# A change to a kernel

A Trainium2 kernel in raw Bass. Each change is traced through the code before it is run; then its result is given, and at the end why.

## The inputs

From the reference program:

~~~python
D_MODEL = 1024
BATCH = 1
SEQ = 128
DEPTH = 2
DEC_BATCH = 1
DEC_SEQ = 256
PAST_LEN = 128
GRID_W = 64
N_BRANCH = 4
BRANCH_W = D_MODEL // 4
POOL_GROUPS = 4
POOL_GC = BRANCH_W // POOL_GROUPS
POOL_WINDOWS = (2, 4, 8, 16)
DA_HEADS = 4
DA_HD = BRANCH_W // DA_HEADS
DA_D = DA_HD // 2
FT_GROUPS = 4
FT_GC = BRANCH_W // FT_GROUPS
MLA_HEADS = 4
MLA_NOPE = 64
MLA_ROPE = 32
MLA_V = 64
MLA_QK = MLA_NOPE + MLA_ROPE
Q_LORA = 192
KV_LORA = 128
FFN_HIDDEN = 2816
CONV_W = 3
ROPE_BASE = 10000.0
EPS = 1e-6
Q_BLOCK = 128
GATE_COLS = N_BRANCH * D_MODEL
POOL_COLS = BRANCH_W
DA_COLS = 3 * DA_HEADS * DA_HD
FT_COLS = BRANCH_W
MLA_COLS = Q_LORA + KV_LORA + MLA_ROPE
IN_COLS = GATE_COLS + POOL_COLS + DA_COLS + FT_COLS + MLA_COLS
IN_SPLITS = [GATE_COLS, GATE_COLS + POOL_COLS, GATE_COLS + POOL_COLS + DA_COLS,
             GATE_COLS + POOL_COLS + DA_COLS + FT_COLS]
kernel_name = 'hybrid_diffusion_prefix_trunk_step'
~~~

The reference program's inputs, by name, type and shape:

~~~text
x_prompt: float32 [1, 128, 1024]
x_sample: float32 [1, 256, 1024]
c: float32 [1, 1024]
c_ctx: float32 [1024]
cache_diff_k: float32 [1, 2, 128, 4, 64]
cache_diff_v: float32 [1, 2, 128, 4, 64]
cache_mla_ckv: float32 [1, 2, 128, 128]
cache_mla_krope: float32 [1, 2, 128, 32]
w_ada: float32 [2, 1024, 6144]
b_ada: float32 [2, 6144]
g_norm1: float32 [2, 1024]
g_norm2: float32 [2, 1024]
w_in: float32 [2, 1024, 5728]
pool_w: float32 [2, 4, 64, 64]
pool_scale: float32 [2, 256]
diff_qnorm: float32 [2, 32]
diff_knorm: float32 [2, 32]
diff_lambda: float32 [2, 4, 32]
diff_subln: float32 [2, 64]
mla_qa_norm: float32 [2, 192]
w_uq: float32 [2, 192, 384]
mla_kv_norm: float32 [2, 128]
w_ukv: float32 [2, 128, 512]
mla_qnorm: float32 [2, 96]
mla_knorm: float32 [2, 96]
w_branch: float32 [2, 4, 256, 1024]
w_out: float32 [2, 1024, 1024]
w_up: float32 [2, 1024, 5632]
conv_w: float32 [2, 3, 5632]
conv_b: float32 [2, 5632]
w_down: float32 [2, 2816, 1024]
~~~

## The kernel

This version passes the check below. Parts that the changes do not touch are left out, as marked.

~~~python
import math
from contextlib import ExitStack
import concourse.bass as bass
from concourse import mybir
F32 = mybir.dt.float32
F32R = mybir.dt.float32r
ACT = mybir.ActivationFunctionType
ALU = mybir.AluOpType
AX = mybir.AxisListType.X
P = 128
D = 1024
KD = D // P
DEPTH = 2
CTX, LAT, PAST = 128, 256, 128
L0 = CTX
TOK = CTX + LAT
GRID_W = 64
HEADS = 4
HD = 64
DAD = 32
QKW = 96
NOPE, ROPE, VW = 64, 32, 64
QL, KVL = 192, 128
FFN = 2816
FB = FFN // P
EPS = 1e-6
WINDOWS = (2, 4, 8, 16)
UNIT = KD * P
SLOTS = 4
U_MIX, U_GATE, U_BR, U_OUT, U_UP, U_DN = 13, 32, 8, 8, 2 * FB, 3 * KD
G0 = U_MIX
B0 = G0 + U_GATE
# ... lines 33 to 38 left out
HEAD = 16
# ... lines 40 to 62 stand in the diff
SINGLE = (16, 17)
UQ_BANK, UK_BANK = (3, 2, 6, 7), (2, 6, 7, 4)
FOURIER_BANK, POOL_BANK = (5, 2, 6), (3, 7)
STEPS = 24
MIX = ["xa0", "xa1", "q0", "q1", "k0", "k1", "xc0", "xc1", "v0", "v1", "cq", "ckv", "cqr"]
PJ = {n: i for i, n in enumerate(("xa0", "xa1", "xc0", "xc1", "q0", "q1", "k0", "k1", "cq", "ckv", "cqr"))}
SPLIT_ORDER = (0, 1, 4, 5, 2, 3, 6, 7)
SQUARES = 5
# ... lines 71 to 73 left out
SUM_BANK = (4, 3)
# ... lines 75 to 86 left out
SQUARED = ("q0", "q1", "k0", "k1", "cq", "ckv", "cqr")
# ... lines 88 to 98 left out
HALVES = HALF_C + HALF_L
# ... lines 100 to 110 left out
        self.eng, self.sem, self.n = eng, sem, 0
# ... lines 112 to 114 left out
    def wait(self, but=0):
        self.eng.wait_ge(self.sem, self.n - but)
def program(nc, stream, start_w, ada_w, ada_rows, start_ada, params, caches, consts, time_consts, x_in, cond,
            y_out, k_out, v_out, ckv_out, krope_out):
    ctx = ExitStack()
    with ctx:
        def tile(name, width, offset, dt=F32, parts=P):
            offset = -(-offset // 32) * 32
            return nc.alloc_sbuf_tensor_at(name, [parts, width], dt, offset=offset), offset + 4 * width
        def sem(name):
            return ctx.enter_context(nc.semaphore(name))
        def blocks(t, width=TOK):
            return t[:, :].rearrange("p (k t) -> p k t", t=width)
# ... lines 128 to 130 left out
        late_t, _ = tile("gated_late", KD * TOK, o)
# ... lines 132 to 140 left out
        ada, ada_at = [], o
# ... lines 142 to 147 left out
        wide_t, o = tile("wide", KD * TOK, o)
# ... lines 149 to 155 left out
        bias_t, o = tile("bias_next", KD * 3, o)
# ... lines 157 to 167 left out
        prep_end = o
# ... lines 169 to 180 stand in the diff
        lamp_t = tile("lam_prod", 2 * DAD, o)[0]
# ... lines 182 to 184 left out
        brh_t, o = tile("branch_hi", 6 * TOK, att, F32R)
        brl_t, _ = tile("branch_lo", 8 * TOK, first_at, F32R)
        mhi_t, o = tile("merged_hi", KD * TOK, o, F32R)
        mlo_t, o = tile("merged_lo", KD * TOK, o, F32R)
# ... lines 189 to 194 left out
        headb_t, _ = tile("ada_head_b", HOLE_LOW * UNIT, alo_at)
        spread_t, spread_end = tile("cond_spread", 2 * D, heada_end)
        prod_t, prod_end = tile("row_products", D, spread_end)
# ... lines 198 to 203 left out
        for end in (rs_at, val_at):
# ... lines 205 to 217 left out
            start_ada_buf.append(t)
# ... lines 219 to 225 stand in the diff
        val, vm = blocks(val_t, HEADS * HD), blocks(vm_t, HEADS * VW)
        conds = blocks(conds_t, STRIP)
# ... lines 228 to 233 stand in the diff
        gated = [wide[:, 0:4, :], wide[:, 4:8, :], late[:, 0:4, :], late[:, 4:8, :]]
        msum = blocks(ms_t)
        branch_hi = [brh[:, SPLIT_ORDER.index(b)] if b < 6 else ahi[:, b] for b in range(8)]
# ... lines 237 to 245 left out
        waves = [rs_t[:, 2 * b * HALVES:2 * (b + 1) * HALVES].rearrange("p (q c) -> p q c", q=2) for b in range(2)]
# ... lines 247 to 254 left out
        def pc(name, a=0, b=None, p0=0, p1=P):
            lo, hi = PCOL[name]
            return par[p0:p1, lo + a:(hi if b is None else lo + b)]
# ... lines 258 to 266 left out
        def row_spread(g):
            return cn[strip(g), CCOL["ident"][0] + 32 * g:CCOL["ident"][0] + 32 * g + 1].to_broadcast([32, QKW])
        bank = [ctx.enter_context(nc.psum_tensor(f"bank{i}", [P, 512], F32)) for i in range(8)]
# ... lines 270 to 276 stand in the diff
        cond_turned = sem("cond_turned")
        rows_read, spread_stored, spread_loaded = sem("rows_read"), sem("spread_stored"), sem("spread_loaded")
# ... lines 279 to 289 left out
        hi_ready, lo_ready, unit_done, ada_done = sem("hi_ready"), sem("lo_ready"), sem("unit_done"), sem("ada_done")
# ... lines 291 to 294 left out
        mod_read = sem("mod_read")
# ... lines 296 to 298 left out
        da_normed, ckv_normed, da_roped = sem("da_normed"), sem("ckv_normed"), sem("da_roped")
# ... lines 300 to 304 left out
        vm_done, vm_out, mla_roped = sem("vm_done"), sem("vm_out"), sem("mla_roped")
        pooled = sem("pooled")
        fourier_read, fourier_out = sem("fourier_read"), sem("fourier_out")
        tm1_done, tm1_out, tm2_done, tm2_out = sem("tm1_done"), sem("tm1_out"), sem("tm2_done"), sem("tm2_out")
# ... lines 309 to 311 left out
        subsq, subss, subrs, sub_out = sem("sub_sq"), sem("sub_ss"), sem("sub_rstd"), sem("sub_out")
        br_hi, br_lo = sem("branch_hi"), sem("branch_lo")
# ... lines 314 to 318 left out
        FROM = 1
# ... lines 320 to 329 stand in the diff
                             ).then_inc(norm_ada_loaded[n // 4], 16)
            def load_hole_ada(n):
                c = HOLE_ADA + n
# ... lines 333 to 342 stand in the diff
                c0, c1 = h * KD // 2 * TOK, (h + 1) * KD // 2 * TOK
                sp.dma_start(x_t[:, c0:c1], x_in[:, c0:c1]).then_inc(x_loaded[h], 16)
            sp.dma_start(par[:, 0:HEAD_PARAMS], params[0:1, :, 0:HEAD_PARAMS].rearrange("a p n -> (a p) n")
                         ).then_inc(head_par_loaded, 16)
            for j in range(KD):
                if j >= START_ADA:
                    sp.wait_ge(ada_done, 2 * (j - START_ADA + 1))
# ... lines 350 to 353 left out
            for l in range(DEPTH):
# ... lines 355 to 361 left out
                def load_params(c0, c1, done):
                    sp.dma_start(par[:, c0:c1], params[l:l + 1, :, c0:c1].rearrange("a p n -> (a p) n")).then_inc(done, 16)
# ... lines 364 to 367 left out
                sp.dma_start(ca[:, :], caches[l:l + 1, :, :].rearrange("a p n -> (a p) n")).then_inc(par_loaded, 16)
# ... lines 369 to 401 stand in the diff
                for u in range(O0 + SLOTS, P0 + SLOTS):
                    load_unit(u)
# ... lines 404 to 413 stand in the diff
                for i in range(U_UP // SLOTS):
# ... lines 415 to 421 stand in the diff
                                     ).then_inc(head_par_loaded, 16)
                if l < DEPTH - 1:
                    for n, u in enumerate(range(D0 + SLOTS, UNITS + SLOTS)):
                        load_unit(u)
                        if n == 1:
                            sp.wait_ge(mlp_lo, FROM + 1 + (l + 1) * FB)
# ... lines 428 to 434 stand in the diff
            for k0, k1 in ((0, 6), (6, 7), (7, 8)):
                sp.wait_ge(x2_ready, FROM + (DEPTH - 1) * KD + k1)
                sp.dma_start(y_out[:, k0 * TOK:k1 * TOK], x_t[:, k0 * TOK:k1 * TOK]).then_inc(y_stored, 16)
            sp.wait_ge(y_stored, 48)
            sp.wait_ge(stored, 16 * 4 * DEPTH)
        @block.gpsimd
        def _(pool):
            nc.gpsimd.memset(small[:, 0:1], EPS).then_inc(eps_ready, 1)
            own = Links(pool, pool_own)
            for l in range(DEPTH):
                def sum_squares(n):
                    at = (l * 2 + n - 1) * SQUARES
# ... lines 447 to 490 left out
                pool.dma_start(ckv_out[l:l + 1, :, :].rearrange("a p n -> (a p) n"),
                               pj[:, PJ["ckv"], 0:CTX]).then_inc(stored, 16)
                for i, (rows, w) in enumerate(((dn, win_b), (up, win_a))):
                    for c, t, n in pieces:
                        G.tensor_tensor(zz[rows, 0:2, t:t + n], w[rows, :, c:c + n], src[rows, :, t:t + n], ALU.subtract
                                        ).then_inc(pooled, 1)
                    pool.wait_ge(pooled, l * 4 + 2 * i + 2)
# ... lines 498 to 504 stand in the diff
                                                ).then_inc(fourier_out, 1)
                        nc.gpsimd.tensor_tensor(out[:, t + n - 1:t + h:-1], even[:, c + 1:c + h], odd[:, c + 1:c + h], ALU.subtract
# ... lines 507 to 517 left out
        def _(act):
            def A(out, in_, func, **kw):
                return nc.scalar.activation(out, in_, func, **kw)
# ... lines 521 to 534 left out
            for l in range(DEPTH):
                def split(u, i=0):
                    n = l * UNITS + i * SLOTS + u - SKIP
                    s = n % SLOTS
                    act.wait_ge(raw_loaded[s], 16 * (n // SLOTS + 1))
                    if n >= SLOTS:
                        act.wait_ge(unit_done, FROM + SKIP + n - SLOTS + 1)
                    A(whi[s][:, :], raw[s][:, :], ACT.Copy).then_inc(hi_ready, 1)
# ... lines 543 to 636 left out
                A(vm[:, 2:4, :], bank[3][:, :].rearrange("p (t c) -> p t c", t=2), ACT.Copy).then_inc(vm_out, 1)
# ... lines 638 to 640 left out
                split(G0 + 9)
                for t in range(3):
                    act.wait_ge(tm1_done, l * 3 + 1 + t)
# ... lines 644 to 650 stand in the diff
                    A(waves[b], bank[4 + b][:, :].rearrange("p (q c) -> p q c", q=2)[:, :, 0:HALVES], ACT.Copy).then_inc(fourier_read, 1)
                tanhs()
                def turn_out(i):
                    act.wait_ge(turned, l * STEPS + i + 1)
                    act.wait_ge(av_done, FROM + l * STEPS // 2 + i // 2)
                    n = P if (i // 4) % 3 == 0 else 3 * P
# ... lines 657 to 663 stand in the diff
                    maps = 2 if i < 12 else 1
# ... lines 665 to 667 left out
                    for m in range(maps):
                        ins = A(exps[:, i % 2, m, 0:n], bank[score_bank(i, m)][:, 0:n], ACT.Exp,
                                scale=DAD ** -0.5 if i < 12 else QKW ** -0.5,
                                bias=small[:, c + 2 + m:c + 3 + m], accum_out=small[:, c + 4 + m:c + 5 + m])
# ... lines 672 to 681 left out
                    if i < PREP_GATES:
                        act.wait_ge(gate_ready, l * U_GATE + i + 1)
                        A(gates[i], gates[i], ACT.Tanh, scale=0.5)
                    if i == 16:
                        logs()
# ... lines 687 to 696 stand in the diff
                act.wait_ge(unit_done, FROM + l * UNITS + B0)
# ... lines 698 to 756 left out
        def _(dve):
# ... lines 758 to 774 left out
            for h in range(2):
                dve.wait_ge(x_loaded[h], 16)
                xs = x[:, 4 * h + 2:4 * h + 4, :]
                V.tensor_tensor(wide[:, 4 * h + 2:4 * h + 4, :], xs, xs, ALU.mult).then_inc(start_sq_dve, 1)
                dve.wait_ge(start_sq_dve, h + 1)
                dve.wait_ge(start_sq_act, h + 1)
# ... lines 781 to 786 stand in the diff
                    s = n % SLOTS
                    dve.wait_ge(hi_ready, n + 1)
                    V.tensor_tensor(wlo[s][:, :], raw[s][:, :], whi[s][:, :].bitcast(F32), ALU.subtract).then_inc(lo_ready, 1)
                def low(out, full, high):
                    return V.tensor_tensor(out, full, high.bitcast(F32), ALU.subtract)
                def modulation(at, q):
                    b, c0 = mod_bank(at, q)
                    k0, t0 = 8 * CHUNK[q], LAT if q == 4 else 0
                    dve.wait_ge(ada_done, ADA_AT[at, q, KD - 1] + 1)
                    own.wait()
                    V.transpose(rt_t[:, t0:t0 + KD * STRIP], bank[b][:, c0:c0 + KD * STRIP]).then_inc(mod_read, 1)
                    dve.wait_ge(mod_read, FROM + READ_AT[at, q] + 1)
                    ins = V.tensor_tensor(mod[:, k0:k0 + KD, :], turned_mod[:, t0 // STRIP:t0 // STRIP + KD, 0:2],
                                          pc("b_ada", k0, k0 + KD).unsqueeze(2).to_broadcast([P, KD, 2]), ALU.add)
                    if q == 5:
# ... lines 802 to 826 stand in the diff
                def scales(out, k0, gain):
                    own.wait()
                    own(V.scalar_tensor_tensor(out, mod[:, k0:k0 + KD, :], 1.0,
                                               pc(gain).unsqueeze(2).to_broadcast([P, KD, 2]), ALU.add, ALU.mult))
                def norm(n):
                    scale, shift = (sc1, mod[:, 0:8, :]) if n == 0 else (sc2, mod[:, 24:32, :])
# ... lines 833 to 891 left out
                def lambdas():
# ... lines 893 to 896 left out
                    own.wait()
# ... lines 898 to 900 left out
                    own.wait()
# ... lines 902 to 908 stand in the diff
                        for i, (name, gain) in enumerate((("q0", "qn"), ("q1", "qn"), ("k0", "kn"), ("k1", "kn"))):
                            dve.wait_ge(da_spread, l * 4 + i + 1)
                            r = pj[:, PJ[name], :]
                            V.scalar_tensor_tensor(r, r, pc(gain), bank[2 + i][:, 0:TOK], ALU.mult, ALU.mult).then_inc(da_normed, 1)
                    if u == U_MIX - 1:
                        for i, (n0, n1) in enumerate((("q0", "q1"), ("k0", "k1"))):
                            dve.wait_ge(da_normed, l * 4 + 2 * i + 2)
                            dve.wait_ge(da_roped, FROM + l * 2 + i)
# ... lines 917 to 919 left out
                            own.wait()
                            own(V.tensor_tensor(tmp, tmp, cc("sin").unsqueeze(1).to_broadcast([P, 2, LAT]), ALU.mult))
# ... lines 922 to 931 stand in the diff
                dve.wait_ge(prs, l * 3 + 3)
                r = pj[:, PJ["cq"], :]
                own(V.scalar_tensor_tensor(r, r, pc("qa_a"), rs_t[:, 4 * TOK:5 * TOK], ALU.mult, ALU.mult))
                own.wait()
# ... lines 936 to 944 stand in the diff
                src = ca[NOPE:QKW, HC - PAST:HC].unsqueeze(1).to_broadcast([ROPE, HEADS, PAST])
                V.tensor_copy(kmp[NOPE:QKW, :, :], src).then_inc(kr_copied, 1)
                dve.wait_ge(uk_done, l * 5 + 1)
# ... lines 948 to 954 stand in the diff
                for h in range(HEADS):
# ... lines 956 to 962 stand in the diff
# ... lines 963 to 966 left out
                    dve.wait_ge(mla_roped, FROM + l * 4 + i)
                    tmp = rt_t[NOPE:QKW, :].rearrange("p (b t) -> p b t", b=2)
                    own(V.stream_shuffle(tmp, xs, ROTATE))
                    own.wait()
                    own(V.tensor_tensor(tmp, tmp, cc("sin", NOPE, QKW).unsqueeze(1).to_broadcast([ROPE, 2, LAT]), ALU.mult))
# ... lines 972 to 978 stand in the diff
                                           ALU.mult, ALU.mult).then_inc(uk_normed, 1)
                dve.wait_ge(ukrs, (l + 1) * 2)
# ... lines 981 to 998 stand in the diff
# ... lines 999 to 1002 left out
                    own.wait()
                    V.tensor_scalar(small[:, c + 2:c + 2 + maps], small[:, c:c + maps],
                                    -(DAD if i < 12 else QKW) ** -0.5, None, ALU.mult).then_inc(nm_ready, 1)
                for i in range(STEPS):
# ... lines 1007 to 1025 left out
                    if maps == 2:
                        own(V.tensor_tensor(ri[:, 1:2], ri[:, 1:2], NEGLAM, ALU.mult))
                        own(V.tensor_scalar(a0, a0, ri[:, 0:1], None, ALU.mult))
                        own.wait()
                        V.scalar_tensor_tensor(a0, exps[:, i % 2, 1, 0:n], ri[:, 1:2], a0, ALU.mult, ALU.add).then_inc(probs_ready, 1)
                    else:
                        V.tensor_scalar(a0, a0, ri[:, 0:1], None, ALU.mult).then_inc(probs_ready, 1)
                    if i == 18:
# ... lines 1034 to 1048 stand in the diff
                                           ALU.mult, ALU.subtract).then_inc(mrg_lo, 1)
# ... lines 1050 to 1077 left out
                for d in range(KD):
                    dve.wait_ge(unit_done, FROM + l * UNITS + O0 + d + 1)
                    residual(d, OUT_BANK[d % 4], 16, x1_ready)
# ... lines 1081 to 1087 stand in the diff
                modulation(l, 5)
                for i in range(FB // 2):
                    for j in range(2):
# ... lines 1091 to 1109 left out
                        own.wait()
                        dve.wait_ge(conv_v, FROM + p + 2)
                        V.scalar_tensor_tensor(f[:, 3, :], f[:, 2, :], 0.5, f[:, 1, :], ALU.mult, ALU.mult).then_inc(mlp_full, 1)
                        split(u + 4, i)
                        dve.wait_ge(mlp_hi, p + 1)
# ... lines 1115 to 1143 stand in the diff
            T = nc.tensor
            def modulate(w, c):
                at, q, k = ADA_ORDER[c]
                b, c0 = mod_bank(at, q)
                n = 2 * P
                for strip in range(4):
                    p0 = STRIP * strip
# ... lines 1151 to 1164 stand in the diff
                    if n % 4 == 0:
                        pe.wait_ge(norm_ada_loaded[n // 4], 64 * (l + 1))
                    modulate(norm_ada[n], NORM_ADA[l] + n)
            def hole_units():
                pe.wait_ge(mod_read, FROM + READ_AT[1, 3])
# ... lines 1170 to 1174 left out
            for l in range(DEPTH):
# ... lines 1176 to 1277 left out
                for u in range(3 if l else SKIP, U_MIX):
                    if MIX[u] == "v0":
                        values(u)
                    elif MIX[u] in PJ:
# ... lines 1282 to 1291 left out
                                         start=True, stop=True).then_inc(da_spread, 1)
# ... lines 1293 to 1301 stand in the diff
                    if g < 2:
                        pe.wait_ge(mix_out, (l + 1) * U_MIX - 1 + g)
                    else:
# ... lines 1305 to 1311 stand in the diff
                T.matmul(bank[6][:, 0:TOK], cc("ones", 0, NOPE), wide[0:NOPE, 6, :], start=False, stop=True).then_inc(pss, 1)
# ... lines 1313 to 1448 left out
                for i in range(STEPS):
# ... lines 1450 to 1468 left out
                    if i == 16:
                        pe.wait_ge(subsq, l + 1)
                        for b in range(2):
                            T.matmul(bank[(6, 3)[b]][:, 0:TOK], cc("ones64"), wide[:, b, :], start=True, stop=True).then_inc(subss, 1)
# ... lines 1473 to 1482 stand in the diff
                    if use >= 7:
                        pe.wait_ge(gated_ready, FROM + l * KD * 4 + use - 6)
                    else:
# ... lines 1486 to 1488 left out
                                            (av_out, FROM + (l + 1) * 6))[use]
# ... lines 1490 to 1496 stand in the diff
                        unit_ready(B0 + d)
                    branch(d, n)
                    if (d, n) == (0, 0):
# ... lines 1500 to 1505 stand in the diff
                group(O0, OUT_BANK[0:3], MH, ML, lambda k: pe.wait_ge(mrg_lo, l * KD + k + 1), lag=2)
                pe.wait_ge(gated_ready, FROM + (l + 1) * KD * 4)
                for d in range(3, KD):
                    unit_ready(O0 + d)
                    if d >= SLOTS:
                        pe.wait_ge(x1_ready, FROM + l * KD + d - SLOTS + 1)
# ... lines 1512 to 1552 left out
        rows = fn((t // GRID_W).astype(f)[None, :] * inv[:, None])
# ... lines 1554 to 1571 left out
def kernel(**inputs):
# ... lines 1573 to 1581 left out
    ada = np.zeros((len(ADA_ORDER), P, UNIT), f)
    par = np.zeros((DEPTH, P, PW), f)
    cache = np.zeros((DEPTH, P, HC), f)
    for l in range(DEPTH):
# ... lines 1586 to 1588 left out
        last = np.zeros((D, P), f)
# ... lines 1590 to 1606 left out
        for c, (at, q, k) in enumerate(ADA_ORDER):
# ... lines 1608 to 1637 left out
        cache[l, :, 0:256] = w["cache_diff_k"][0, l].reshape(PAST, 2, P).transpose(2, 1, 0).reshape(P, 256)
# ... lines 1639 to 1646 stand in the diff
    x_in = np.zeros((P, KD, TOK), f)
    x_in[:, :, 0:CTX] = w["x_prompt"][0].reshape(CTX, KD, P).transpose(2, 1, 0)
# ... lines 1649 to 1668 left out
    return tuple(np.ascontiguousarray(a) for a in (y_prompt, y_sample, k, v, ckv, kr))
~~~

## The check

Each version is built for the chip and then run in the instruction-level simulator with its race detector on. The run must end, and the outputs must be finite and agree with the reference within bounds. A version can fail by a data race, a semaphore race, a deadlock, NaN or inf, wrong values, a read of memory that it has not written, or a refusal by the build. The simulator fills memory that was never written with NaN and refuses most reads of bytes that still belong to an earlier tile.

## Change 1, to the kernel above

~~~diff
--- before.py
+++ after.py
@@ -40,23 +40,30 @@
 START_ADA = 6
 WARM = 11
 CHUNK = (1, 0, 2, 3, 4, 5)
-ADA_ORDER = [(0, q, k) for q in range(6) for k in range(KD)] + [(1, q, k) for q in range(3, 6) for k in range(KD)]
+ADA_ORDER = [(0, 0, k) for k in range(KD)] + [(0, 1, k) for k in range(KD)]
+for _at, _q in ((0, 4), (0, 5), (1, 3), (1, 5)):
+    ADA_ORDER += [(_at, _q, k) for k in range(KD)]
 ADA_AT = {unit: c for c, unit in enumerate(ADA_ORDER)}
-READ_AT = {pair: n for n, pair in enumerate([(0, q) for q in range(6)] + [(1, q) for q in range(3, 6)])}
-ATTN_ADA = (HEAD + KD, 56)
-MIX_ADA = (7, 9, 10, 12)
-NORM_ADA = (40, 64)
-HOLE_ADA = 48
-RING = [*range(16, 40), *range(56, 64)]
-ADA_STEP = ([0] * 12 + [2, 0, 2, 2, 0, 2, 0, 2, 0, 2, 2, 2], [0] * 12 + [2, 0, 2, 0, 2, 0, 2, 0, 0, 0, 0, 0])
-ADA_TAIL = (0, 0)
-MOD_STEP = ({18: 3}, {})
-ROWS = [(q, e) for q in range(3) for e in range(KD)]
-ROW_OPS = 2 * len(ROWS)
-UP_ROWS = 2 * (FB // 2)
-DOWN_ROWS = [UP_ROWS + n for n in (4, 8, 11, 14, 17, 20, 23, 26)]
+READ_AT = {pair: n for n, pair in enumerate([(0, 0), (0, 1), (0, 4), (0, 5), (1, 3), (1, 5)])}
+RING = HEAD
+RING_STEPS = (20, 22)
+RING_LOADS = (18, 20, 22)
+RING_BRANCHES = ((0, 2), (2, 3))
+NORM_ADA = (24, 40)
+HOLE_ADA = 32
+ROWS = [(0, q, e) for q in (2, 3) for e in range(KD)]
+ATTN_BLOCKS = len(ROWS)
+ROWS += [(1, q, e) for q in range(3) for e in range(KD)]
+MLP_BLOCKS = len(ROWS)
+ROWS += [(1, 4, e) for e in range(KD)]
+ROWS_DONE = {pair: 2 * ROWS.index((*pair, KD - 1)) + 2 for pair in ((0, 2), (0, 3), (1, 0), (1, 1), (1, 2), (1, 4))}
+DOWN_LAST = (2, 2, 1, 1, 1, 1, 1, 1)
 HOLE_LOW = 3
 ROW_LOADS = (0, 1, 3, 5, 7, 9, 11, 13, 14, 16, 18, 20)
+MIX_ROWS = ({10: 2, 11: 2, 12: 2, 13: 1, 14: 1, 15: 2, 16: 1, 17: 2, 18: 1, 19: 1, 20: 1, 21: 1, 22: 1},
+            {u: 1 for u in range(5, 21)})
+STEP_ROWS = ({0: 1, 1: 1, 2: 1, 3: 1, 13: 2, 14: 2, 15: 2, 16: 2, 17: 2}, {})
+BR = (4, 5, 2, 3, 6, 7, 0, 1)
 STRIP = 32
 PREP_GATES = 8
 SCORE_BANK = (2, 3, 6, 7)
@@ -169,12 +176,17 @@
         gate_b, o = tile("gates_b", (U_GATE - PREP_GATES) * TOK, tail)
         o = max(o, prep_end)
         first_at = o
+        spread_mix_t, spread_end = tile("cond_spread_mix", 2 * D, prep_end)
+        prod_mix_t, prod_end = tile("row_products_mix", D, spread_end)
+        assert prod_end <= first_at + 4 * 4 * TOK
         br_t, o = tile("branch", 8 * TOK, o)
         val_at = o
         val_t, o = tile("val", 3 * HEADS * HD, o)
         vm_t, o = tile("mla_val", 4 * HEADS * VW, o)
         att = o
         pj_t, o = tile("proj", len(PJ) * TOK, att)
+        prod_att_t, prod_end = tile("row_products_attention", D, att + 4 * TOK * PJ["q0"])
+        assert prod_end <= att + 4 * TOK * PJ["cq"]
         qm_t, o = tile("mla_q", HEADS * TOK, o)
         km_t, o = tile("mla_k", HEADS * TOK, o)
         kmp_t, o = tile("mla_k_past", HEADS * PAST, o)
@@ -219,7 +231,7 @@
         assert o <= rt_end - 4 * 2 * LAT
         late = blocks(late_t)
         x, ahi, alo, wide = blocks(x_t), blocks(ahi_t), blocks(alo_t), blocks(wide_t)
-        mhi, mlo, br, pj = blocks(mhi_t), blocks(mlo_t), blocks(br_t), blocks(pj_t)
+        mhi, mlo, brs, pj = blocks(mhi_t), blocks(mlo_t), blocks(br_t), blocks(pj_t)
         brl, brh = blocks(brl_t), blocks(brh_t)
         ghi, glo = blocks(ghi_t), blocks(glo_t)
         qm, km, kmp = blocks(qm_t), blocks(km_t), blocks(kmp_t, PAST)
@@ -228,6 +240,7 @@
         condx = condx_t[:, :].rearrange("p (k c) -> p k c", c=2)
         crow = condx_t[:, :].rearrange("p (t k) -> p t k", k=KD)
         heada, headb, spread = blocks(heada_t, UNIT), blocks(headb_t, UNIT), blocks(spread_t, D)
+        spread_mix = blocks(spread_mix_t, D)
         hole = [headb[:, n] for n in range(HOLE_LOW)] + [heada[:, n] for n in range(KD - HOLE_LOW)]
         cond_rows = nc.dram_tensor("cond_rows", (2, P, KD), F32, kind="Internal").ap()
         mod, sc1, sc2 = blocks(mod_t, 2), blocks(sc1_t, 2), blocks(sc2_t, 2)
@@ -270,7 +283,8 @@
         RANGES = ((0, CTX, 0), (L0, TOK, 1))
         TILES = (0, L0, L0 + P)
         raw_loaded = [sem(f"raw_loaded{s}") for s in range(SLOTS)]
-        ada_loaded = [sem(f"ada_loaded{s}") for s in range(2)]
+        ring_loaded = [sem(f"ring_loaded{s}") for s in range(2)]
+        attn_spread = sem("attn_spread_loaded")
         norm_ada_loaded = [sem(f"norm_ada_loaded{n}") for n in range(2)]
         hole_ada_loaded = [sem(f"hole_ada_loaded{n}") for n in range(2)]
         rows_loaded = [sem(f"rows_loaded{n}") for n in range(2)]
@@ -320,10 +334,13 @@
         block = ctx.enter_context(nc.Block())
         @block.sync
         def _(sp):
-            def load_ada(n):
-                c = RING[n]
-                sp.wait_ge(ada_done, max(RING[n - 2] + 1, HEAD) if n >= 2 else HEAD)
-                sp.dma_start(ada[n % 2][:, :], ada_w[c - HEAD:c - HEAD + 1, :, :].rearrange("a p n -> (a p) n")).then_inc(ada_loaded[n % 2], 16)
+            def load_ring(n):
+                if n < 2:
+                    sp.wait_ge(rows_read, 2 * ATTN_BLOCKS)
+                else:
+                    sp.wait_ge(ada_done, RING + n - 1)
+                c = RING + n
+                sp.dma_start(ada[n % 2][:, :], ada_w[c - HEAD:c - HEAD + 1, :, :].rearrange("a p n -> (a p) n")).then_inc(ring_loaded[n % 2], 16)
             def load_norm_ada(l, n):
                 c = NORM_ADA[l] + n
                 sp.dma_start(norm_ada[n][:, :], ada_w[c - HEAD:c - HEAD + 1, :, :].rearrange("a p n -> (a p) n")
@@ -333,10 +350,23 @@
                 sp.dma_start(hole[n], ada_w[c - HEAD:c - HEAD + 1, :, :].rearrange("a p n -> (a p) n")
                              ).then_inc(hole_ada_loaded[n // 4], 16)
             def load_rows(b):
-                if b >= 2:
+                if b < 2:
+                    sp.wait_ge(ada_done, HEAD)
+                else:
                     sp.wait_ge(rows_read, 2 * (b - 1))
+                    if b in (ATTN_BLOCKS, ATTN_BLOCKS + 1):
+                        sp.wait_ge(ada_done, RING + KD)
                 sp.dma_start(ada[b % 2][:, :], ada_rows[b:b + 1, :, :].rearrange("a p n -> (a p) n")).then_inc(rows_loaded[b % 2], 16)
-            ring = 0
+            row, row_ops = 0, 0
+            def load_rows_behind(ops, end):
+                nonlocal row, row_ops
+                row_ops += ops
+                while row < end and 2 * (row - 1) <= row_ops:
+                    load_rows(row)
+                    row += 1
+            def load_spread(out):
+                sp.dma_start(out[:, :], cond_rows.rearrange("t p k -> (t p k)").unsqueeze(0).to_broadcast([P, 2 * D])
+                             ).then_inc(attn_spread, 16)
             sp.dma_start(cond_t[:, :], cond).then_inc(cond_loaded, 16)
             sp.dma_start(cn[:, 0:P], consts[:, 0:P]).then_inc(ones_loaded, 16)
             for h in range(2):
@@ -369,33 +399,33 @@
                 if l == 0:
                     sp.dma_start(cn[:, P:CW], consts[:, P:CW]).then_inc(consts_loaded, 16)
                 sp.wait_ge(x2_ready, FROM + l * KD)
-                if l > 0:
-                    sp.wait_ge(rows_read, ROW_OPS)
-                load_ada(ring)
-                load_ada(ring + 1)
-                ring += 2
                 if l == 0:
+                    sp.wait_ge(cond_turned, 1)
+                    sp.dma_start(cond_rows.rearrange("t p k -> p t k"), crow).then_inc(spread_stored, 16)
+                    load_rows_behind(0, ATTN_BLOCKS)
                     sp.wait_ge(unit_done, FROM + SKIP)
+                    sp.wait_ge(spread_stored, 16)
+                else:
+                    row_ops = ROWS_DONE[1, 2]
+                    load_rows_behind(0, len(ROWS))
+                load_spread(spread_mix_t)
                 sp.dma_start(tc[:, :], time_consts).then_inc(tc_loaded, 16)
                 first_step = G0 + PREP_GATES
                 for u in range(SLOTS if l else SKIP + SLOTS, first_step + SLOTS):
                     load_unit(u)
-                    if l == 0 and u - SLOTS in MIX_ADA:
-                        load_ada(ring)
-                        load_ada(ring + 1)
-                        ring += 2
-                last = RING.index(ATTN_ADA[l]) + sum(ADA_STEP[l]) + ADA_TAIL[l]
+                    load_rows_behind(MIX_ROWS[l].get(u - 2, 0), len(ROWS) if l else ATTN_BLOCKS)
                 for i in range(STEPS):
-                    for _ in range(ADA_STEP[l][i]):
-                        if ring < last:
-                            load_ada(ring)
-                            ring += 1
                     load_unit(first_step + SLOTS + i)
+                    if l == 0:
+                        load_rows_behind(STEP_ROWS[l].get(i, 0), ATTN_BLOCKS)
+                        if i in RING_LOADS:
+                            load_ring(2 * RING_LOADS.index(i))
+                            load_ring(2 * RING_LOADS.index(i) + 1)
                 for u in range(first_step + SLOTS + STEPS, O0 + SLOTS):
                     load_unit(u)
-                if l == 0:
-                    sp.wait_ge(cond_turned, 1)
-                    sp.dma_start(cond_rows.rearrange("t p k -> p t k"), crow).then_inc(spread_stored, 16)
+                    if l == 0 and u == B0 + SLOTS:
+                        load_ring(6)
+                        load_ring(7)
                 sp.wait_ge(gated_ready, FROM + (l + 1) * KD * 4)
                 for n in range(4):
                     load_norm_ada(l, n)
@@ -404,10 +434,7 @@
                     if u - O0 - SLOTS in (1, 2, 3, 4):
                         load_norm_ada(l, u - O0 - 1)
                 if l < DEPTH - 1:
-                    sp.wait_ge(ada_done, RING[ring - 1] + 1)
-                    load_rows(0)
-                    load_rows(1)
-                    sp.wait_ge(spread_stored, 16)
+                    load_rows_behind(0, MLP_BLOCKS)
                     sp.dma_start(spread_t[:, :], cond_rows.rearrange("t p k -> (t p k)").unsqueeze(0).to_broadcast([P, 2 * D])
                                  ).then_inc(spread_loaded, 16)
                     sp.dma_start(bias_t[:, :], params[l + 1, :, PCOL["b_ada"][0]:PCOL["b_ada"][0] + 3 * KD]).then_inc(spread_loaded, 16)
@@ -415,7 +442,7 @@
                     for j in range(SLOTS):
                         load_unit(P0 + SLOTS + j, i)
                     if l < DEPTH - 1 and i >= 1:
-                        load_rows(i + 1)
+                        load_rows_behind(2, MLP_BLOCKS)
                     if l < DEPTH - 1 and i == 1:
                         sp.wait_ge(gate2_ready, l + 1)
                         sp.dma_start(par[:, 0:HEAD_PARAMS], params[l + 1:l + 2, :, 0:HEAD_PARAMS].rearrange("a p n -> (a p) n")
@@ -428,7 +455,7 @@
                         if 2 <= n < 2 + KD:
                             load_hole_ada(n - 2)
                         if n in ROW_LOADS:
-                            load_rows(UP_ROWS // 2 + 1 + ROW_LOADS.index(n))
+                            load_rows_behind(2, MLP_BLOCKS)
                 else:
                     for u in range(D0 + SLOTS, UNITS):
                         load_unit(u)
@@ -498,7 +525,7 @@
                 pool.wait_ge(stored, l * 64 + 64)
                 for b in range(2):
                     pool.wait_ge(fourier_read, l * 2 + b + 1)
-                    even, odd, out = waves[b][:, 0, :], waves[b][:, 1, :], br[:, 4 + b, :]
+                    even, odd, out = waves[b][:, 0, :], waves[b][:, 1, :], brs[:, BR[4 + b], :]
                     for c, t, n in ((0, 0, CTX), (HALF_C, L0, LAT)):
                         h = n // 2
                         nc.gpsimd.tensor_tensor(out[:, t:t + h + 1], even[:, c:c + h + 1], odd[:, c:c + h + 1], ALU.add
@@ -644,7 +671,7 @@
                     A(fa[:, t, :], bank[FOURIER_BANK[t]][:, :], ACT.Copy).then_inc(tm1_out, 1)
                 for b in range(2):
                     act.wait_ge(tm2_done, l * 4 + b + 1)
-                    A(br[:, b, :], bank[POOL_BANK[b]][:, 0:TOK], ACT.Copy, scale=pc("pool_scale", b, b + 1)).then_inc(tm2_out, 1)
+                    A(brs[:, BR[b], :], bank[POOL_BANK[b]][:, 0:TOK], ACT.Copy, scale=pc("pool_scale", b, b + 1)).then_inc(tm2_out, 1)
                 gate(7)
                 for b in range(2):
                     act.wait_ge(tm2_done, l * 4 + b + 3)
@@ -657,7 +684,7 @@
                     A(pts[i % 2][:, 0:n], bank[4][:, 0:n], ACT.Copy).then_inc(turned_out, 1)
                 def split_branch(n):
                     b = SPLIT_ORDER[n]
-                    A(branch_hi[b], br[:, b, :], ACT.Copy).then_inc(br_hi, 1)
+                    A(branch_hi[b], brs[:, BR[b], :], ACT.Copy).then_inc(br_hi, 1)
                 for i in range(STEPS):
                     if i >= 2:
                         turn_out(i - 2)
@@ -687,10 +714,12 @@
                         rstds([(wide[:, 2 + b, :], bank[(6, 3)[b]][:, 0:TOK], HD, subrs, (subss, l * 2 + b + 1))
                                for b in range(2)])
                         tanhs()
+                    if i == 19 and l == 0:
+                        act.wait_ge(rows_read, 2 * ATTN_BLOCKS)
                     gate(PREP_GATES + i)
                     if i == 14:
                         act.wait_ge(av_out, FROM + l * 6 + 3)
-                        A(wide[:, 0:2, :], br[:, 2:4, :], ACT.Square).then_inc(subsq, 1)
+                        A(wide[:, 0:2, :], brs[:, BR[2]:BR[2] + 2, :], ACT.Square).then_inc(subsq, 1)
                 turn_out(STEPS - 2)
                 split(B0 + 2)
                 turn_out(STEPS - 1)
@@ -781,6 +810,7 @@
                 V.tensor_tensor(wide[:, 4 * h:4 * h + 2, :], wide[:, 4 * h:4 * h + 2, :], wide[:, 4 * h + 2:4 * h + 4, :],
                                 ALU.add).then_inc(start_sq_sum, 1)
             own = Links(dve, dve_own)
+            row_op = 0
             for l in range(DEPTH):
                 def split(u, i=0):
                     n = l * UNITS + i * SLOTS + u - SKIP
@@ -802,25 +832,31 @@
                         ins.then_inc(gate2_ready, 1)
                     else:
                         own(ins)
-                def row_products(o0, o1):
-                    for o in range(o0, o1):
+                def row_products(n, tile, out):
+                    nonlocal row_op
+                    for o in range(row_op, row_op + n):
                         b, t = o // 2, o % 2
-                        q, e = ROWS[b]
-                        if o == 0:
-                            dve.wait_ge(spread_loaded, 32)
+                        _, q, e = ROWS[b]
                         if t == 0:
                             dve.wait_ge(rows_loaded[b % 2], 16 * (b // 2 + 1))
                         at = 8 * CHUNK[q] + e
                         if o > 0:
                             dve.wait_ge(rows_read, o)
-                        V.scalar_tensor_tensor(prod_t[:, :], ada[b % 2][:, :], 1.0, spread[:, t, :], ALU.mult, ALU.mult,
+                        V.scalar_tensor_tensor(out[:, :], ada[b % 2][:, :], 1.0, tile[:, t, :], ALU.mult, ALU.mult,
                                                accum_out=mod[:, at, t:t + 1]).then_inc(rows_read, 1)
-                def row_bias(q):
+                    row_op += n
+                def split_and_rows(u):
+                    split(u)
+                    if u in MIX_ROWS[l]:
+                        dve.wait_ge(attn_spread, 32 * l + 16)
+                        row_products(MIX_ROWS[l][u], spread_mix, prod_mix_t)
+                def row_bias(at, q):
                     k0 = 8 * CHUNK[q]
-                    dve.wait_ge(rows_read, 2 * KD * (q + 1))
+                    dve.wait_ge(rows_read, ROWS_DONE[at, q])
+                    bias = bias_t[:, k0:k0 + KD] if at > l else pc("b_ada", k0, k0 + KD)
                     ins = V.tensor_tensor(mod[:, k0:k0 + KD, :], mod[:, k0:k0 + KD, :],
-                                          bias_t[:, k0:k0 + KD].unsqueeze(2).to_broadcast([P, KD, 2]), ALU.add)
-                    if q == 1:
+                                          bias.unsqueeze(2).to_broadcast([P, KD, 2]), ALU.add)
+                    if (at, q) == (1, 1):
                         ins.then_inc(shift_ready, 1)
                     else:
                         own(ins)
@@ -902,7 +938,7 @@
                     own(V.tensor_tensor(NEGLAM, NEGLAM, pc("lam_init"), ALU.subtract))
                     own(V.tensor_tensor(GSUB, pc("subln"), pc("one_minus_init"), ALU.mult))
                 for u in range(1 if l else SKIP + 1, U_MIX):
-                    split(u + 2)
+                    split_and_rows(u + 2)
                     if u == U_MIX - 4:
                         lambdas()
                     if u == U_MIX - 2:
@@ -922,10 +958,6 @@
                             own(V.tensor_tensor(xs, xs, cc("cos").unsqueeze(1).to_broadcast([P, 2, LAT]), ALU.mult))
                             own.wait()
                             V.tensor_tensor(xs, xs, tmp, ALU.add).then_inc(da_roped, 1)
-                if l == 0:
-                    dve.wait_ge(da_roped, FROM + 2)
-                    modulation(0, 2)
-                    own.wait()
                 dve.wait_ge(prs, l * 3 + 2)
                 r = pj[:, PJ["ckv"], :]
                 own(V.scalar_tensor_tensor(r, r, pc("kvn"), z_t[:, 0:TOK], ALU.mult, ALU.mult))
@@ -936,9 +968,9 @@
                 r = pj[0:NOPE, PJ["cqr"], :]
                 V.scalar_tensor_tensor(r, r, pc("qa_b", p1=NOPE), rs_t[0:NOPE, 4 * TOK:5 * TOK], ALU.mult, ALU.mult
                                        ).then_inc(ckv_normed, 1)
-                split(G0 + 2)
-                split(G0 + 3)
-                split(G0 + 4)
+                split_and_rows(G0 + 2)
+                split_and_rows(G0 + 3)
+                split_and_rows(G0 + 4)
                 dve.wait_ge(mix_out, (l + 1) * U_MIX)
                 src = pj[NOPE:QKW, PJ["cqr"], :].unsqueeze(1).to_broadcast([ROPE, HEADS, TOK])
                 V.tensor_copy(km[NOPE:QKW, :, :], src).then_inc(kr_copied, 1)
@@ -948,7 +980,7 @@
                 for h in range(2):
                     ins = V.tensor_copy(kmp[0:NOPE, h:HEADS:2, :], bank[2][half(h), 0:2 * PAST].rearrange("p (h t) -> p h t", h=2))
                 ins.then_inc(uk_out, 1)
-                split(G0 + 5)
+                split_and_rows(G0 + 5)
                 for h in range(HEADS):
                     dve.wait_ge(uk_done, l * 5 + h + 2)
                     V.tensor_copy(km[0:NOPE, h, :], bank[4 + h // 2][half(h), 0:TOK]).then_inc(uk_out, 1)
@@ -956,7 +988,7 @@
                     dve.wait_ge(uq_spread, l * HEADS + h + 1)
                     V.scalar_tensor_tensor(qm[0:QKW, h, :], qm[0:QKW, h, :], pc("mqn", p1=QKW), bank[UQ_BANK[h]][0:QKW, 0:TOK],
                                            ALU.mult, ALU.mult).then_inc(uq_normed, 1)
-                split(G0 + 6)
+                split_and_rows(G0 + 6)
                 def rope(i):
                     t, h = (qm, km)[i // 2], 2 * (i % 2)
                     if i < 2:
@@ -972,7 +1004,7 @@
                     own(V.tensor_tensor(xs, xs, cc("cos", NOPE, QKW).unsqueeze(1).to_broadcast([ROPE, 2, LAT]), ALU.mult))
                     own.wait()
                     V.tensor_tensor(xs, xs, tmp, ALU.add).then_inc(mla_roped, 1)
-                split(G0 + 7)
+                split_and_rows(G0 + 7)
                 for h in range(HEADS):
                     dve.wait_ge(uk_spread, l * HEADS + h + 1)
                     V.scalar_tensor_tensor(km[0:QKW, h, :], km[0:QKW, h, :], pc("mkn", p1=QKW), bank[UK_BANK[h]][0:QKW, 0:TOK],
@@ -981,18 +1013,20 @@
                 V.scalar_tensor_tensor(kmp_t[0:QKW, :], kmp_t[0:QKW, :], pc("mkn", p1=QKW),
                                        rs_t[0:QKW, 4 * TOK:4 * TOK + 512], ALU.mult, ALU.mult).then_inc(uk_normed, 1)
                 rope(0)
-                split(G0 + 8)
+                split_and_rows(G0 + 8)
                 rope(1)
-                split(G0 + 9)
+                split_and_rows(G0 + 9)
                 def attention_out(i):
                     n, c0 = (2 if i < 12 else 6), TILES[(i // 4) % 3]
                     dve.wait_ge(av_done, FROM + (l * STEPS + i + 1) // 2)
-                    V.tensor_copy(br[:, n:n + 2, c0:c0 + P],
+                    if l == 0 and i == 15:
+                        dve.wait_ge(rows_read, 2 * ATTN_BLOCKS)
+                    V.tensor_copy(brs[:, BR[n]:BR[n] + 2, c0:c0 + P],
                                   bank[5][:, 0:2 * P].rearrange("p (b t) -> p b t", b=2)).then_inc(av_out, 1)
                 def low_branch(n):
                     b = SPLIT_ORDER[n]
                     dve.wait_ge(br_hi, l * 8 + n + 1)
-                    low(brl[:, b, :], br[:, b, :], branch_hi[b]).then_inc(br_lo, 1)
+                    low(brl[:, BR[b], :], brs[:, BR[b], :], branch_hi[b]).then_inc(br_lo, 1)
                 def maxima(i):
                     maps = 2 if i < 12 else 1
                     n = P if (i // 4) % 3 == 0 else 3 * P
@@ -1034,15 +1068,17 @@
                         dve.wait_ge(av_out, FROM + l * 6 + 3)
                         for b in range(2):
                             dve.wait_ge(subrs, l * 2 + b + 1)
-                            r = br[:, 2 + b, :]
+                            r = brs[:, BR[2 + b], :]
                             V.scalar_tensor_tensor(r, r, GSUB, wide[:, 2 + b, :], ALU.mult, ALU.mult).then_inc(sub_out, 1)
                     if i in (12, 14):
                         rope(i // 2 - 4)
-                    if i in MOD_STEP[l]:
-                        dve.wait_ge(mla_roped, FROM + (l + 1) * 4)
-                        modulation(l, MOD_STEP[l][i])
                     split(G0 + PREP_GATES + i + 2)
+                    if i in STEP_ROWS[l]:
+                        row_products(STEP_ROWS[l][i], spread_mix, prod_mix_t if i < 6 else prod_att_t)
                 split(B0 + 2)
+                if l == 0:
+                    row_bias(0, 2)
+                    row_bias(0, 3)
                 def merged_low(d):
                     dve.wait_ge(mrg_hi, l * KD + d + 1)
                     V.scalar_tensor_tensor(mlo[:, d, :], msum[:, d % 4, :], 0.5, mhi[:, d, :].bitcast(F32),
@@ -1081,7 +1117,10 @@
                     if d < KD - 1:
                         split(O0 + d + 3)
                     if d == 0:
-                        modulation(l, 4)
+                        if l == 0:
+                            modulation(0, 4)
+                        else:
+                            row_bias(1, 4)
                         scales(sc2, 32, "g2")
                 split(P0 + 2)
                 norm(1)
@@ -1115,29 +1154,27 @@
                         low(glo[:, i * 2 + j, :], f[:, 3, :],
                             ghi[:, i * 2 + j, :]).then_inc(mlp_lo, 1)
                         if l < DEPTH - 1:
-                            row_products(i * 2 + j, i * 2 + j + 1)
+                            dve.wait_ge(spread_loaded, 32)
+                            row_products(1, spread, prod_t)
                 if l < DEPTH - 1:
                     dve.wait_ge(head_par_loaded, 16 * l + 32)
-                    row_bias(0)
+                    row_bias(1, 0)
                     scales(sc1, 8, "g1")
                 dve.wait_ge(gate2_ready, l + 1)
-                rows = UP_ROWS
                 for d in range(KD):
                     for u in range(3 * d, 3 * d + 3):
                         if u + 3 < U_DN:
                             split(D0 + u + 3)
                         if l < DEPTH - 1:
-                            more = DOWN_ROWS[d] if u == 3 * d + 2 else rows + 1
-                            row_products(rows, more)
-                            rows = more
+                            row_products(DOWN_LAST[d] if u == 3 * d + 2 else 1, spread, prod_t)
                     if d == KD - 1 and l < DEPTH - 1:
                         split(UNITS)
                         split(UNITS + 1)
                     dve.wait_ge(unit_done, FROM + l * UNITS + D0 + 3 * d + 3)
                     residual(d, d % 4, 40, x2_ready)
                 if l < DEPTH - 1:
-                    row_bias(1)
-                    row_bias(2)
+                    row_bias(1, 1)
+                    row_bias(1, 2)
                     split(UNITS + 2)
         @block.tensor
         def _(pe):
@@ -1151,14 +1188,12 @@
                     ins = T.matmul(bank[b][p0:p0 + STRIP, c0:c0 + n], conds[:, k, :], w[:, strip * n:(strip + 1) * n],
                                    start=k == 0, stop=k == KD - 1)
                 ins.then_inc(ada_done, 1)
-            def ring_ada(c0, c1):
-                for c in range(c0, c1):
-                    at, q, k = ADA_ORDER[c]
-                    n = RING.index(c)
-                    if k == 0:
-                        pe.wait_ge(mod_read, FROM + READ_AT[at, q])
-                    pe.wait_ge(ada_loaded[n % 2], 16 * (n // 2 + 1))
-                    modulate(ada[n % 2], c)
+            def ring_units(n0, n1):
+                if n0 == 0:
+                    pe.wait_ge(mod_read, FROM + READ_AT[0, 4])
+                for n in range(n0, n1):
+                    pe.wait_ge(ring_loaded[n % 2], 16 * (n // 2 + 1))
+                    modulate(ada[n % 2], RING + n)
             def norm_units(l):
                 pe.wait_ge(mod_read, FROM + READ_AT[l, 5])
                 for n in range(KD):
@@ -1293,9 +1328,6 @@
                         unit_ready(u)
                         pe.wait_ge(mix_out, l * U_MIX + u - 1 if l or u > SKIP else 2)
                         dense(bank[u % 2][:, 0:TOK], u, range(KD), HI, LO).then_inc(unit_done, 1)
-                    if l == 0 and MIX[u] != "v1" and u + (MIX[u] == "v0") in MIX_ADA:
-                        c = HEAD + 2 * MIX_ADA.index(u + (MIX[u] == "v0"))
-                        ring_ada(c, c + 2)
                 def gate(g):
                     u = G0 + g
                     unit_ready(u)
@@ -1305,7 +1337,7 @@
                         pe.wait_ge(gate_ready, l * U_GATE + g - 1)
                     dense(bank[u % 2][:, 0:TOK], u, range(KD), HI, LO).then_inc(unit_done, 1)
                 gate(0)
-                pe.wait_ge(mod_read, FROM + READ_AT[l, 3] + l)
+                pe.wait_ge(mod_read, FROM + 2 if l == 0 else FROM + READ_AT[1, 3] + 1)
                 pe.wait_ge(psq, l * 7 + 7)
                 T.matmul(bank[7][:, 0:TOK], cc("ones"), wide[:, 5, :], start=True, stop=True).then_inc(pss, 1)
                 T.matmul(bank[6][:, 0:TOK], cc("ones"), wide[:, 4, :], start=True, stop=False)
@@ -1473,10 +1505,9 @@
                     gate(PREP_GATES + i)
                     if i >= 3 and i % 2 == 1:
                         weigh(i - 2)
-                    c = ATTN_ADA[l] + sum(ADA_STEP[l][:i])
-                    ring_ada(c, c + ADA_STEP[l][i])
-                c = ATTN_ADA[l] + sum(ADA_STEP[l])
-                ring_ada(c, c + ADA_TAIL[l])
+                    if l == 0 and i in RING_STEPS:
+                        n = 2 * RING_STEPS.index(i)
+                        ring_units(n, n + 2)
                 turn(STEPS - 2)
                 def branch(d, n):
                     use = BRANCH.index((d, n))
@@ -1490,7 +1521,7 @@
                         pe.wait_ge(semaphore, count)
                     pe.wait_ge(br_lo, l * 8 + (2, 6, 4, 8)[n])
                     ins = dense(bank[branch_bank[4 * d + n]][:, 0:TOK], B0 + d, (2 * n, 2 * n + 1),
-                                branch_hi[2 * n:2 * n + 2], [brl[:, 2 * n, :], brl[:, 2 * n + 1, :]])
+                                branch_hi[2 * n:2 * n + 2], [brl[:, BR[2 * n], :], brl[:, BR[2 * n + 1], :]])
                     ins.then_inc(br_done if n < 3 else unit_done, 1)
                 for d, n in BRANCH:
                     if n == 0:
@@ -1500,6 +1531,9 @@
                         turn(STEPS - 1)
                     if (d, n) == (0, 2):
                         weigh(STEPS - 1)
+                    if l == 0 and (d, n) in RING_BRANCHES:
+                        c = 4 + 2 * RING_BRANCHES.index((d, n))
+                        ring_units(c, c + 2)
                 MH = [mhi[:, k, :] for k in range(KD)]
                 ML = [mlo[:, k, :] for k in range(KD)]
                 pe.wait_ge(gated_ready, FROM + (l + 1) * KD * 4 - 4)
@@ -1639,8 +1673,8 @@
         cache[l, :, 256:512] = w["cache_diff_v"][0, l].reshape(PAST, 256)
         cache[l, :, 512:640] = w["cache_mla_ckv"][0, l].T
         cache[l, NOPE:QKW, 640:768] = w["cache_mla_krope"][0, l].T
-    m = w["w_ada"][1].reshape(KD, P, 6, KD, P).transpose(2, 3, 4, 1, 0).reshape(6, KD, P, D)
-    ada_rows = np.stack([m[CHUNK[q], e] for q, e in ROWS])
+    m = w["w_ada"].reshape(DEPTH, KD, P, 6, KD, P).transpose(0, 3, 4, 5, 2, 1).reshape(DEPTH, 6, KD, P, D)
+    ada_rows = np.stack([m[at, CHUNK[q], e] for at, q, e in ROWS])
     start_w = stream[0:SKIP].reshape(SKIP, P, KD, P).transpose(2, 1, 0, 3).reshape(KD, P, SKIP * P)
     start_ada = (w["w_ada"][0][:, 0:2 * D].reshape(KD, P, 2, KD, 4, STRIP).transpose(3, 1, 0, 4, 2, 5)
                  .reshape(KD, P, 2 * UNIT))
~~~

### Trace

1. The diff, in order, without judgement.
   - Constants: `ADA_ORDER` becomes (0,0),(0,1),(0,4),(0,5),(1,3),(1,5), 48 units. `ROWS` becomes 48 blocks. `MIX_ROWS`, `STEP_ROWS`, `DOWN_LAST` and `BR` are new.
   - Tiles: `cond_spread_mix` and `row_products_mix` sit at `prep_end`; `row_products_attention` lies over pj from q0.
   - `br` becomes `brs`, indexed through `BR`.
   - Semaphores: `ada_loaded` goes; `ring_loaded[2]` and `attn_spread` come.
   - sync: `load_ring`, `load_rows_behind`, `load_spread`; the `cond_rows` store moves to the start of layer 0.
   - gpsimd and scalar: `BR` indices, and a `rows_read` wait at step 19 of layer 0.
   - vector: `row_products(n, tile, out)`, `split_and_rows`, `row_bias(at, q)`; `modulation(0,2)`, `modulation(0,3)` and `modulation(1,4)` go.
   - tensor: `ring_units` at steps 20 and 22 and branches (0,2),(2,3); one `mod_read` wait changes.
   - host: `ada_rows` now covers both layers.

2. Row totals. `ATTN_BLOCKS` = 16, `MLP_BLOCKS` = 16 + 24 = 40, `len(ROWS)` = 48. `ROWS_DONE` is 16, 32, 48, 64, 80, 96. `MIX_ROWS[0]` sums to 2+2+2+1+1+2+1+2+1+1+1+1+1 = 18 and `STEP_ROWS[0]` to 4 + 10 = 14, in all 32 = 2·16. The up phase gives 22 ops and the down phase 16 + 10 = 26, so 32 + 48 = 80. `MIX_ROWS[1]` gives 16, so 96. Each total meets its `row_bias` wait.

3. Are all keys visited? DVE calls `split_and_rows(u + 2)` up to u = 12, argument 14, then G0+2 to G0+9, which is 15 to 22. In layer 1 the arguments run from 3, so keys 5 to 20 are met. On sync, `MIX_ROWS[l].get(u - 2, 0)` has u to 24, thus key 22. Every key is seen on both sides.

4. Can the row loader stall against DVE? At the start, 2·(row−1) ≤ 0 admits rows 0 and 1. With `row_ops` = r, r//2 + 2 blocks are issued and cover more than r + 2 ops, while DVE takes at most two at a key. A middle trip: at r = 32 rows 16 and 17 are issued, their waits being `rows_read` ≥ 30 and 32 and `ada_done` ≥ 24. After the up loop r = 52 and 27 blocks are issued; twelve `ROW_LOADS` give r = 76 and 40 blocks. In layer 1 `row_ops` = 80 issues 40 and 41, waiting for 78 and 80, which DVE has passed. No stall comes from `rows_read`.

5. Ring counts. `load_ring(0)` and `(1)` wait for `rows_read` ≥ 32, reached at DVE step 17. `load_ring(2)` waits for `ada_done` ≥ 16 + 1, which is the end of ring unit 0, the last user of that buffer. Loads 6 and 7 wait for 21 and 22; units 4 and 5 run at branch (0,2). `NORM_ADA` = 24 and 40 and `HOLE_ADA` = 32 agree with the order. The `mod_read` waits FROM+2 and FROM+5 match the reads (0,0),(0,1) and then (0,4),(0,5),(1,3). The body of `mod_bank` is left out.

6. Branch slots. `brs[:, BR[b], :]` is written, and `low(brl[:, BR[b], :], brs[:, BR[b], :], ...)` works in place because `branch_lo` starts at `first_at`, as `branch` does. PE reads `brl[:, BR[2 * n], :]` and `brl[:, BR[2 * n + 1], :]`, the slots written. `BR[2]:BR[2] + 2` is 2:4, holding b2 and b3, and `BR[6]` is 0 with b7 in 1. The indices agree.

7. Overlays. The assert limits `prod_end` to four branch slots. Slots 0 and 1 are first written by `attention_out(15)`, behind `rows_read` ≥ 32; late gates are held by the same count at step 19. `prod_mix_t` is last written at step 3 of layer 0. `prod_att_t` takes 4096 bytes: q0, q1 and 256 columns of k0. Does the store of k0 finish before step 13? The issuing lines and the DVE waits between are left out, so this stays open.

8. Now the new semaphore `attn_spread`. Its only increment is in `load_spread`: one `sp.dma_start(out[:, :], ...)` with `.then_inc(attn_spread, 16)`. `load_spread` is new in this change, so no unchanged line can call it, and the diff holds one call, `load_spread(spread_mix_t)`, after the `if l == 0 ... else`. The MLP copy into `spread_t` increments `spread_loaded` instead. The Trainium skill's DMA page says that a DMA's completion brings its semaphore to the full 16, as a count over engines. So the value is 16 after layer 0's load and 32 after layer 1's, and never more, `DEPTH` being 2.

9. The waits: `dve.wait_ge(attn_spread, 32 * l + 16)`. For l = 0 the count is 16, which the first load meets. For l = 1 it is 48. The first visit in layer 1 is `split_and_rows(5)` at u = 3, since 5 is a key of `MIX_ROWS[1]`. The counter stops at 32. Could `32 * l` allow for a second load per layer? `load_spread` takes an `out` argument, but the only tile passed is `spread_mix_t`, and the attention-step products read that same copy with no second load. Nothing printed adds the missing 16.

10. What follows from it: DVE stops before row op 80. `rows_read` stays at 80, no later `split` runs on DVE, `lo_ready` stops, PE stops at a weight unit, `unit_done` stops, and sync stops in `load_unit`. No engine can free DVE.

11. Layer 0's start: sync waits for `cond_turned` ≥ 1 before the first store. The increment is left out. `spread_stored` ≥ 16 orders the store of `cond_rows` before the broadcast read of it, so that DRAM pair closes.

12. The host layout: reshape to (DEPTH, KD, P, 6, KD, P) and transpose (0,3,4,5,2,1) give [layer, chunk, e, output, p, k]. Flattened, that is p·KD + k, which matches `cond_rows` as (t p k). Values would be right.

13. Weighing. The row accounting, the slots and the ring close. The open k0 overlay is only a possible race in layer 0. The wait for 48 against a maximum of 32 is certain on every schedule, in layer 1's mix phase. The forecast is a hang there.

Verdict before the run: it deadlocks (chance of passing: 3 in 100).

### Result

The version deadlocked.

~~~text
DeadlockException: Deadlock detected!
simulate(): machine quiescent with 6 timeline(s) still parked — deadlock:
  Core 0: DVE is stuck at I-4733 (EventSemaphore, just before kernel.py:845): attn_spread_loaded (Sem106) is 32 and must be >= 48. Everything found on this core that adds to it has run; SP I-561 (DMACopy, kernel.py:368) is the last in program order.
  Core 0: SP is stuck at I-574 (DMACopy, kernel.py:359): rows_read (Sem114) is 80 and must be >= 82. DVE I-4734 (TensorScalarPtr, kernel.py:845) would add 1, but comes 1 instruction after I-4733, where DVE is stuck; 15 more instructions would add to it.
  Core 0: PL is stuck at I-971 (EventSemaphore, just before kernel.py:512): da_normed (Sem175) is 4 and must be >= 8. DVE I-4789 (TensorScalarPtr, kernel.py:948) would add 1, but comes 31 instructions after I-4733, where DVE is stuck; 3 more instructions would add to it.
  Core 0: ACT is stuck at I-2121 (Activation, kernel.py:547): unit_done (Sem152) is 136 and must be >= 137. PE I-10527 (Matmult, kernel.py:1221) would add 1, but comes 24 instructions after I-10503, where PE is stuck; 122 more instructions would add to it.
  Core 0: PE is stuck at I-10503 (EventSemaphore, just before kernel.py:1219): lo_ready (Sem151) is 128 and must be >= 129. DVE I-4736 (TensorTensor, kernel.py:819) would add 1, but comes 2 instructions after I-4733, where DVE is stuck; 122 more instructions would add to it.
~~~

## Trying a fix

Steps 8 and 9 found this fault: DVE's `attn_spread_loaded` is 32 and must be 48, since `32 * l + 16` counts two loads per layer against one call of `load_spread`. The parked SP, PL, ACT and PE lines follow, as in step 10. The factor must be 16.

~~~diff
--- before.py
+++ after.py
@@ -849,5 +849,5 @@
                     split(u)
                     if u in MIX_ROWS[l]:
-                        dve.wait_ge(attn_spread, 32 * l + 16)
+                        dve.wait_ge(attn_spread, 16 * l + 16)
                         row_products(MIX_ROWS[l][u], spread_mix, prod_mix_t)
                 def row_bias(at, q):
~~~

Layer 0 still waits for 16, and layer 1 now waits for 32, the full count of both loads, so its copy has landed before `row_products` reads it. No space or increment changes. The remaining risk is what the hang hid: row ops 80 to 95, `row_bias(1, 4)` waiting for 96, and layer 1's reuse of the bytes under `cond_spread_mix` and `row_products_mix`. The printed counts for these close, so a pass is likely. Chance of passing: 90 in 100.

The patched version passed the check.

The run confirms the cure: the hang is gone, and layer 1's row products, `row_bias(1, 4)` and the outputs pass; the patched version was not run on a chip. No order is added and nothing of the change is given up. The forecast's open risk did not show in the check. One correction to the cause, which says "as in step 10": that step puts SP in `load_unit` and names neither PL nor ACT. SP parks in `load_rows`. The try also says that the printed counts for the remaining risks close. That holds for the row ops and the wait for 96. The other users of the bytes under `cond_spread_mix` and `row_products_mix` stand partly in left-out lines, so their reuse in layer 1 rests on the run alone.

## Why change 1 failed

A wait above the sum of all increments that can reach its semaphore never ends. The rule comes from the code and the message. The Trainium skill's page on debugging hangs lists unsatisfiable semaphore waits as a cause of hangs, so a chip would likely hang too (not run). Before the change the row products waited on `spread_loaded` only at `o == 0`, for a constant 32, two loads of 16, with no layer factor to get wrong.

The trace in hindsight. Steps 8 and 9 decided it, and they hold.

Step 4 is false in "27 blocks are issued": with `row_ops` 52 the test `2 * (row - 1) <= row_ops` admits row 27, so 28 blocks are issued. Step 10 is false in "sync stops in `load_unit`": SP parks on `rows_read` ≥ 82, the wait of `load_rows(42)`.

Step 3 rests on the left-out `SKIP` for its first argument in layer 0. Step 5 leaves `mod_bank` open, step 7 the k0 overlay, and step 11 `cond_turned`. The patched version keeps all of these, so the check found no fault in them; that settles nothing about a chip.

To carry over. When a change adds a semaphore counted across layers, sum its increments per layer and compare the total with each wait at every layer index, since the first layer can pass with a wrong factor.
